# A change to a kernel

A Trainium2 kernel in Tile. Each change is traced through the code before it is run; then its result is given, and at the end why.

## The inputs

From the reference program:

~~~python
D_MODEL = 1024
BATCH = 1
SEQ = 512
DEPTH = 1
DEC_BATCH = 1
DEC_SEQ = 2048
PAST_LEN = 128
N_HEADS = 8
QK_NOPE = 64
QK_ROPE = 32
V_DIM = 64
Q_RANK = 256
KV_RANK = 128
ATTN_W = N_HEADS * V_DIM
Q_BLOCK = 128
ROPE_THETA = 10000.0
SSM_W = D_MODEL // 2
SSM_GROUP = 16
SSM_GROUPS = SSM_W // SSM_GROUP
SSM_STATE = 64
N_DIR = 2
DT_MIN = 1e-3
DT_MAX = 1e-1
IN_W = Q_RANK + KV_RANK + QK_ROPE + SSM_W
MIX_W = ATTN_W + SSM_W
D_FF = 4 * D_MODEL
EPS = 1e-6
kernel_name = "hymba_s5_mla_encoder"
_first_inputs = setup_inputs
_narrow_inputs = setup_inputs
~~~

The reference program's inputs, by name, type and shape:

~~~text
x_prompt: float32 [1, 512, 1024]
x_sample: float32 [1, 2048, 1024]
norm1_g: float32 [1, 1024]
w_in: float32 [1, 1024, 928]
q_norm_g: float32 [1, 256]
w_uq: float32 [1, 256, 768]
kv_norm_g: float32 [1, 128]
w_ukv: float32 [1, 128, 1024]
lam_re: float32 [1, 2, 32, 64]
lam_im: float32 [1, 2, 32, 64]
log_dt: float32 [1, 2, 32]
b_re: float32 [1, 2, 32, 64, 16]
b_im: float32 [1, 2, 32, 64, 16]
c_re: float32 [1, 2, 32, 16, 64]
c_im: float32 [1, 2, 32, 16, 64]
d_skip: float32 [1, 512]
w_glu: float32 [1, 512, 512]
b_glu: float32 [1, 512]
attn_out_g: float32 [1, 512]
ssm_out_g: float32 [1, 512]
w_out: float32 [1, 1024, 1024]
norm2_g: float32 [1, 1024]
w_mlp1: float32 [1, 1024, 4096]
w_mlp2: float32 [1, 4096, 1024]
final_g: float32 [1024]
~~~

## The kernel

This version passes the check below. Parts that the changes do not touch are left out, as marked.

~~~python
from contextlib import ExitStack
import numpy as np
import concourse.bass as bass
import concourse.tile as tile
from concourse import mybir
F32 = mybir.dt.float32
F32R = mybir.dt.float32r
AF = mybir.ActivationFunctionType
ALU = mybir.AluOpType
AX = mybir.AxisListType
PSUM = bass.MemoryType.PSUM
D = 1024
TP, TS = 512, 2048
T = TP + TS
NB = T // 512
H = 8
G = 32
EPS = 1e-6
SCALE = 1.0 / float(np.sqrt(96.0))
NJ = 322
FF = 4096
NG = 2
ENG = mybir.EngineType
ATT_COST = 1.2
MANUAL = (ENG.PE, ENG.Activation, ENG.DVE, ENG.Pool, ENG.SP)
def order(n):
    return np.arange(n).reshape(n // 8, 8).T.reshape(-1)
def result(gen):
    while True:
        try:
            next(gen)
        except StopIteration as e:
            return e.value
class Weights:
    DMA, HI, LO = 6, 3, 2
    def __init__(self, build, pool, raw_pool, srcs):
        self.build, self.pool, self.raw_pool, self.srcs = build, pool, raw_pool, srcs
        self.raw, self.tiles = {}, {}
        self.n = [0, 0, 0]
        self.used = 0
    def pump(self):
        b = self.build
        lim = [min(self.used + k + 1, len(self.srcs)) for k in (self.DMA, self.HI, self.LO)]
        for i in range(self.n[2], lim[2]):
            self.cast(i)
            wh, wl = self.tiles[i]
            b.lo(wl, self.raw.pop(i), wh, self.srcs[i][1])
            self.n[2] = i + 1
        for i in range(self.n[1], lim[1]):
            self.cast(i)
        for i in range(self.n[0], lim[0]):
            self.load(i)
    def cast(self, i):
        if i < self.n[1]:
            return
        self.load(i)
        wh = self.pool.tile([128, 4, 128], F32R, tag="wh", name="wh")
        wl = self.pool.tile([128, 4, 128], F32R, tag="wl", name="wl")
        self.build.hi(wh, self.raw[i])
        self.tiles[i] = (wh, wl)
        self.n[1] = i + 1
    def load(self, i):
        if i < self.n[0]:
            return
        raw = self.raw_pool.tile([128, 4, 128], F32, tag="wr", name="wr")
        self.build.dma(raw, self.srcs[i][0])
        self.raw[i] = raw
        self.n[0] = i + 1
    def take(self):
        self.pump()
        self.used += 1
        return self.tiles.pop(self.used - 1)
class Build:
    def __init__(self, tc, ins, outs):
        self.tc, self.nc, self.i, self.o = tc, tc.nc, ins, outs
    def dma(self, out, in_):
        self.nc.sync.dma_start(out=out, in_=in_)
    def hi(self, out, in_, **kw):
        self.nc.scalar.activation(out, in_, AF.Copy, **kw)
    def lo(self, out, in_, hi, eng=None):
        (eng or self.nc.vector).tensor_tensor(out, in_, hi.bitcast(F32), ALU.subtract)
    def mm3(self, ps, wh, wl, xh, xl, start=True, stop=True):
        mm = self.nc.tensor.matmul
        mm(ps, wh, xh, start=start, stop=False)
        mm(ps, wh, xl, start=False, stop=False)
        mm(ps, wl, xh, start=False, stop=stop)
    def pool(self, es, side, name, bufs, psum=False):
        kw = {"space": PSUM} if psum else {}
        return es.enter_context(self.tc.tile_pool(name=name, bufs=bufs, side=side, **kw))
    def constants(self, pool):
        nc = self.nc
        self.ones = pool.tile([128, 128], F32, name="ones")
        nc.vector.memset(self.ones, 1.0)
        self.ident = pool.tile([128, 128], F32, name="ident")
        self.dma(self.ident, self.i["ident"])
        self.mhalf = pool.tile([128, 1], F32, name="mhalf")
        nc.vector.memset(self.mhalf, -0.5)
        self.gains = pool.tile([128, 36], F32, name="gains")
        self.dma(self.gains, self.i["gains"])
        gn = self.gains
        self.g1, self.g2, self.gf = gn[:, 0:8], gn[:, 8:16], gn[:, 16:24]
        self.gm, self.gq, self.gkv = gn[:, 24:32], gn[:, 32:34], gn[:, 34:35]
    def rstd(self, sq, dim, ps_pool, sp, ptag):
        nc = self.nc
        n = sq.shape[-1] // 128
        st = ps_pool.tile([128, n], F32, tag=ptag, name="stat")
        for j in range(n):
            nc.tensor.matmul(st[:, j:j + 1], sq[:, 128 * j:128 * j + 128], self.ones[:, 0:1], start=True, stop=True)
        c = sp.tile([128, n], F32, tag="stcol", name="stcol")
        nc.vector.tensor_scalar(c, st, 1.0 / dim, EPS, ALU.mult, ALU.add)
        yield
        nc.gpsimd.tensor_tensor(c, c, self.mhalf[:, 0:1].to_broadcast([128, n]), ALU.pow)
        yield
        yield
        r = ps_pool.tile([128, 128 * n], F32, tag=ptag, name="rstd")
        for j in range(n):
            nc.tensor.matmul(r[:, 128 * j:128 * j + 128], c[:, j:j + 1].to_broadcast([128, 128]), self.ident,
                             start=True, stop=True)
        return r
    def load_w(self, pool, raw_pool, name, nk, cols, step):
        wh = pool.tile([128, nk, cols], F32R, name=name + "h")
        wl = pool.tile([128, nk, cols], F32R, name=name + "l")
        for k in range(0, nk, step):
            raw = raw_pool.tile([128, step, cols], F32, tag="wraw", name="wraw")
            self.dma(raw, self.i[name][:, k:k + step])
            self.hi(wh[:, k:k + step], raw)
            self.lo(wl[:, k:k + step], raw, wh[:, k:k + step])
        return wh, wl
    def split_x(self, x, xh, xl, k):
        self.hi(xh[:, k], x, scale=self.g1[:, k:k + 1])
        self.nc.vector.scalar_tensor_tensor(xl[:, k], x, self.g1[:, k:k + 1], xh[:, k].bitcast(F32),
                                            ALU.mult, ALU.subtract)
    def ssum(self, x, n, sp, tag):
        nc = self.nc
        w = x.shape[-1]
        sq = sp.tile([128, n, w], F32, tag=tag, name=tag)
        for k in range(n):
            nc.scalar.activation(sq[:, k], x[:, k], AF.Square)
        m = n
        while m > 1:
            m //= 2
            nc.gpsimd.tensor_tensor(sq[:, 0:m], sq[:, 0:m], sq[:, m:2 * m], ALU.add)
        return sq[:, 0]
    def project_in(self, es, name, tiles, nt, xbufs, hbufs, stats, cost):
        nc = self.nc
        S = "right"
        wp = self.pool(es, S, name + "w", 1)
        rp = self.pool(es, S, name + "r", 2)
        xr = self.pool(es, S, name + "x", xbufs)
        xp = self.pool(es, S, name + "h", hbufs)
        op = self.pool(es, S, name + "o", 3)
        pm = self.pool(es, S, name + "p", 3 if stats else 2, True)
        if stats:
            sp = self.pool(es, S, name + "s", 1)
            pst = self.pool(es, S, name + "q", 1, True)
        wh, wl = self.load_w(wp, rp, name, 8, tiles[-1][0] + tiles[-1][1], 1)
        yield 0.0
        for t0 in range(0, T, nt):
            b = t0 // 512
            o_ = slice(t0 % 512, t0 % 512 + nt)
            xh, xl = [], []
            if stats:
                x = xr.tile([128, 8, nt], F32, tag="x", name="x")
                for k in range(0, 8, 4):
                    self.dma(x[:, k:k + 4], self.i["xT"][:, k:k + 4, t0:t0 + nt])
                xs = [x[:, k] for k in range(8)]
            else:
                xs = []
                for k in range(0, 8, 2):
                    x = xr.tile([128, 2, nt], F32, tag="x", name="x")
                    self.dma(x, self.i["xT"][:, k:k + 2, t0:t0 + nt])
                    xs += [x[:, 0], x[:, 1]]
            for k in range(8):
                h_ = xp.tile([128, nt], F32R, tag="xh", name="xh")
                l_ = xp.tile([128, nt], F32R, tag="xl", name="xl")
                self.hi(h_, xs[k], scale=self.g1[:, k:k + 1])
                nc.vector.scalar_tensor_tensor(l_, xs[k], self.g1[:, k:k + 1], h_.bitcast(F32),
                                               ALU.mult, ALU.subtract)
                xh.append(h_)
# ... lines 180 to 183 left out
            for c0, mm, store in tiles:
                ps = pm.tile([128, nt], F32, tag="mm", name="mm")
# ... lines 186 to 188 left out
                o = op.tile([128, nt], F32, tag="o", name="o")
# ... lines 190 to 192 left out
    def store_u(self, m):
        def store(t0, o):
            if t0 < TP:
                d = self.uT[m][:, t0 // 64:(t0 + o.shape[1]) // 64, 0:64]
                j = 64
            else:
                d = self.uT[m][:, (t0 - TP) // 256:(t0 - TP + o.shape[1]) // 256, 64:320]
                j = 256
            self.dma(d, o.rearrange("p (t j) -> p t j", j=j))
        return store
    def store_c(self, m, mm):
        def store(t0, o):
            c = t0 % 512
            self.dma(self.cT[t0 // 512][m, 0:mm, c:c + o.shape[1]], o)
        return store
    def phase_qkv(self, es):
        tc, nc = self.tc, self.nc
        S = "right"
# ... lines 211 to 218 left out
        def norm_split(src, n, gains, dim, tag):
            c = sp.tile([128, n, 512], F32, tag="c" + tag, name="c" + tag)
            self.dma(c, src.rearrange("m p t -> p m t"))
            sq = self.ssum(c, n, sp, "sq")
            r = result(self.rstd(sq, dim, pm, sp, "mm"))
            ch = sp.tile([128, n, 512], F32R, tag="ch" + tag, name="ch" + tag)
            cl = sp.tile([128, n, 512], F32R, tag="cl" + tag, name="cl" + tag)
            for k in range(n):
                nc.vector.scalar_tensor_tensor(c[:, k], c[:, k], gains[:, k:k + 1], r, ALU.mult, ALU.mult)
                self.hi(ch[:, k], c[:, k])
                self.lo(cl[:, k], c[:, k], ch[:, k])
            return ch, cl
        def put(ps, store):
            o = op.tile([128, 2, 512], F32R, tag="qk", name="qk")
            self.hi(o[:, 0], ps)
            self.lo(o[:, 1], ps, o[:, 0])
            store(o.bitcast(F32))
        for b in range(NB):
            tok = slice(b * 512, (b + 1) * 512)
            cq_t = sp.tile([128, 512], F32, tag="cos", name="cos")
            sn_t = sp.tile([128, 512], F32, tag="sin", name="sin")
            sk_t = sp.tile([64, 512], F32, tag="sik", name="sik")
# ... lines 241 to 245 left out
            kr = sp.tile([64, 512], F32, tag="kr", name="kr")
            self.dma(kr, self.cT[b][3, 0:64])
            t1 = sp.tile([32, 512], F32, tag="t1", name="t1")
            t2 = sp.tile([32, 512], F32, tag="t2", name="t2")
# ... lines 250 to 252 left out
            ko = op.tile([32, 2, 512], F32R, tag="qk", name="kro")
# ... lines 254 to 257 left out
            for m in range(4):
                ps = pm.tile([128, 512], F32, tag="mm", name="mm")
                self.mm3(ps, kvh[:, 0, cols(m)], kvl[:, 0, cols(m)], ckh[:, 0], ckl[:, 0])
                def store(o, m=m):
                    self.dma(self.Ks[b][2 * m:2 * m + 2], o)
                put(ps, store)
                yield 1.2
            for t in range(4):
                ps = pm.tile([128, 512], F32, tag="mm", name="mm")
                tt = slice(t * 128, (t + 1) * 128)
                self.mm3(ps, ckh[:, 0, tt], ckl[:, 0, tt], kvh[:, 0, 512:], kvl[:, 0, 512:])
                vo = op.tile([128, 4, 4, 64], F32R, tag="qk", name="vo")
# ... lines 270 to 275 left out
            for m in (4, 5, 0, 1, 2, 3):
                ps = pm.tile([128, 512], F32, tag="mm", name="mm")
# ... lines 278 to 280 left out
                    def store(o, m=m):
                        self.dma(self.Qs[b][2 * m:2 * m + 2, 0:64], o)
                    put(ps, store)
                else:
                    c_ = sp.tile([128, 512], F32, tag=f"rc{m}", name=f"rc{m}")
                    s_ = sp.tile([128, 512], F32, tag=f"rs{m}", name=f"rs{m}")
# ... lines 287 to 294 left out
                            def store(o, r_=r_):
                                self.dma(self.Qs[b][:, 64 + 16 * r_:80 + 16 * r_], o)
                            put(c_, store)
                yield 2.0
    def cmul(self, outr, outi, ar, ai, br, bi, t, engs, conj=False):
        e1, e2 = engs
        t1, t2 = t
        e1.tensor_tensor(t1, ar, br, ALU.mult)
        e2.tensor_tensor(t2, ai, bi, ALU.mult)
        e1.tensor_tensor(outr, t1, t2, ALU.add if conj else ALU.subtract)
        e2.tensor_tensor(t1, ai, br, ALU.mult)
        e1.tensor_tensor(t2, ar, bi, ALU.mult)
        e2.tensor_tensor(outi, t1, t2, ALU.subtract if conj else ALU.add)
    def ssm_prep(self, kp, tp):
        nc = self.nc
        V, S = nc.vector, nc.scalar
        def t32(name, pool=tp, n=32):
            return pool.tile([128, n], F32, name=name)
        par = tp.tile([128, 3, 32], F32, name="par")
# ... lines 314 to 330 left out
        V.scalar_tensor_tensor(r, q, -c3, r, ALU.mult, ALU.add)
        V.tensor_scalar(r, r, 3.1415925, -3.1415925, ALU.min, ALU.max)
        sn, cs = t32("sn"), t32("cs")
        S.activation(sn, r, AF.Sin)
# ... lines 335 to 337 left out
        P = tp.tile([128, 2, 32, 9], F32, name="P")
        tm = tp.tile([128, 2, 32, 16], F32, name="tm")
# ... lines 340 to 351 left out
        e8 = tp.tile([128, 2, 32], F32, name="e8")
        ca, sa = cs, sn
        for s in range(3):
            t1 = t32("sqa")
            dst_c, dst_s = (e8[:, 0], e8[:, 1]) if s == 2 else (t32(f"c{s}"), t32(f"s{s}"))
            V.tensor_tensor(t1, sa, sa, ALU.mult)
            V.tensor_tensor(dst_c, ca, ca, ALU.mult)
# ... lines 359 to 361 left out
        self.r8 = kp.tile([128, 32], F32, name="r8")
# ... lines 363 to 365 left out
        self.pin = kp.tile([128, 2, 32, 8], F32, name="pin")
        pw = tp.tile([128, 2, 32, 8], F32, name="pw")
# ... lines 368 to 371 left out
        self.pout = kp.tile([128, 2, 32, 8], F32, name="pout")
# ... lines 373 to 382 left out
        bf = tp.tile([128, 2, 32], F32, name="bf")
# ... lines 384 to 386 left out
        B = tp.tile([128, 2, 32, 16], F32, name="B")
        self.dma(B, self.i["Bm"])
        self.bb = kp.tile([128, 2, 32, 16], F32, name="bb")
# ... lines 390 to 392 left out
        self.C = kp.tile([128, 2, 32, 16], F32, name="C")
        self.dma(self.C, self.i["Cm"])
        self.nCi = kp.tile([128, 32, 16], F32, name="nCi")
        V.tensor_scalar(self.nCi, self.C[:, 1], -1.0, None, ALU.mult)
        self.Cz = kp.tile([128, 2, 32, 2, 16], F32, name="Cz")
# ... lines 398 to 402 left out
        self.Dc = kp.tile([128, 32], F32, name="Dc")
        self.dma(self.Dc, self.i["Dm"])
        self.mask = kp.tile([128, NJ], F32, name="mask")
        self.dma(self.mask, self.i["mask"])
        self.Es = kp.tile([128, 2, 32, 32], F32, name="Es")
        self.Ek = kp.tile([128, 4, 3, 32], F32, name="Ek")
        E, te = self.Es, tp.tile([128, 2, 32, 16], F32, name="te")
        st_ = tp.tile([128, 2, 32], F32, name="step")
# ... lines 411 to 415 left out
        while w < 512:
            if w < 32:
                bc = lambda c: st_[:, c].unsqueeze(2).to_broadcast([128, 32, w])
                self.cmul(E[:, 0, :, w:2 * w], E[:, 1, :, w:2 * w], E[:, 0, :, 0:w], E[:, 1, :, 0:w],
                          bc(0), bc(1), (te[:, 0, :, 0:w], te[:, 1, :, 0:w]), (V, nc.gpsimd))
            else:
                n = {32: 0, 64: 1, 128: 2, 256: 3}[w]
                V.tensor_copy(self.Ek[:, n, 0:2], st_)
                V.tensor_scalar(self.Ek[:, n, 2], st_[:, 1], -1.0, None, ALU.mult)
            t1, nx = t32("sqe"), tp.tile([128, 2, 32], F32, tag="nx", name="nx")
# ... lines 426 to 432 left out
    def ssm(self, es):
        tc, nc = self.tc, self.nc
        V, S, GP = nc.vector, nc.scalar, nc.gpsimd
        L = "left"
# ... lines 437 to 442 left out
        NU = 2
        Ub = [bp.tile([128, NJ], F32, name=f"U{n}") for n in range(NU)]
# ... lines 445 to 447 left out
        def prep(gb):
            gs = slice(NG * gb, NG * gb + NG)
            shp = [128, NG, 8, 16]
            tm = bp.tile([128, 2, NG, 8, 16], F32, tag="tm", name="tm")
            bh = lambda x: x.unsqueeze(3).to_broadcast(shp)
            bt = lambda x: x.unsqueeze(2).to_broadcast(shp)
            M = bp.tile([128, 2, NG, 8, 16], F32, tag="M", name="M")
            self.cmul(M[:, 0], M[:, 1], bh(self.pin[:, 0, gs]), bh(self.pin[:, 1, gs]),
                      bt(self.bb[:, 0, gs]), bt(self.bb[:, 1, gs]), (tm[:, 0], tm[:, 1]), (GP, GP))
            O = bp.tile([128, 2, NG, 8, 16], F32, tag="O", name="O")
# ... lines 458 to 466 left out
            Oh = wp.tile([128, 2, NG, 128], F32R, tag="Oh", name="Oh")
            Ol = wp.tile([128, 2, NG, 128], F32R, tag="Ol", name="Ol")
# ... lines 469 to 471 left out
            dd = bp.tile([128, NG, 16], F32, tag="dd", name="dd")
            V.tensor_tensor(dd, self.ident[:, 0:16].unsqueeze(1).to_broadcast([128, NG, 16]),
                            self.Dc[:, gs].unsqueeze(2).to_broadcast([128, NG, 16]), ALU.mult)
            ws = bp.tile([128, NG, 2, 16], F32, tag="ws", name="ws")
            kw = ps_y.tile([128, NG, 2, 16], F32, tag="y", name="kw")
# ... lines 477 to 485 left out
            W = self.Wd[gb]
# ... lines 487 to 490 left out
            Tr = bp.tile([128, NG, 128], F32, tag="Tr", name="Tr")
# ... lines 492 to 495 left out
            Th = wp.tile([128, NG, 128], F32R, tag="Th", name="Th")
            Tl = wp.tile([128, NG, 128], F32R, tag="Tl", name="Tl")
            self.hi(Th, Tr)
            self.lo(Tl, Tr, Th, GP)
            Mh = wp.tile([128, 2, NG, 128], F32R, tag="Mh", name="Mh")
            Ml = wp.tile([128, 2, NG, 128], F32R, tag="Ml", name="Ml")
            tr = ps_y.tile([128, 2, NG, 128], F32, tag="y", name="tr")
# ... lines 503 to 508 left out
        def front(gg):
            U = Ub[gg % NU]
# ... lines 511 to 514 left out
            Uh = gp.tile([128, NJ], F32R, tag="Uh", name="Uh")
            Ul = gp.tile([128, NJ], F32R, tag="Ul", name="Ul")
            self.hi(Uh, U)
            self.lo(Ul, U, Uh, GP)
            E = gp.tile([128, 3, NJ], F32, tag="E", name="E")
            GP.tensor_copy(E[:, 0:2, 0:32], self.Es[:, :, gg])
            te = bp.tile([128, 2, 2, 128], F32, tag="te", name="te")
            for n, w in enumerate((32, 64, 128, 256)):
                k = min(w, NJ - w)
                er, ei, en = (self.Ek[:, n, c, gg:gg + 1] for c in range(3))
                S.activation(te[:, 1, 0, 0:k], E[:, 1, 0:k], AF.Copy, scale=en)
# ... lines 526 to 529 left out
            dec = ps_d.tile([128, NJ], F32, tag="dec", name="dec")
            S.activation(dec, self.mask, AF.Copy, scale=self.r8[:, gg:gg + 1])
            return Uh, Ul, E, dec
        def core(gg, ws, fr):
# ... lines 534 to 538 left out
            St = ps_s.tile([128, 2, 512], F32, tag="S", name="S")
# ... lines 540 to 542 left out
            r1 = gp.tile([128, 2, NJ], F32, tag="r1", name="r1")
# ... lines 544 to 552 left out
            for c in (1, 0):
                f_, e_ = slice(c * NJ, c * NJ + NJ), c * NJ + NJ
                back = slice(e_ - 1, c * NJ - 1 if c else None, -1)
                V.tensor_tensor_scan(Yf[64:128, back], dec[64:128, ::-1], rf[64:128, back], 0.0,
                                     ALU.mult, ALU.add)
            Yv = Yf[:, 1:2 * NJ + 1].rearrange("p (c j) -> p c j", c=2)
            x1 = gp.tile([128, 2, NJ], F32, tag="x1", name="x1", bufs=1)
# ... lines 560 to 562 left out
            Xh = gp.tile([128, 2, NJ], F32R, tag="Xh", name="Xh")
            Xl = gp.tile([128, 2, NJ], F32R, tag="Xl", name="Xl")
            self.hi(Xh, Yv)
            self.lo(Xl, Yv, Xh)
            yp = ps_y.tile([128, NJ], F32, tag="y", name="yp")
# ... lines 568 to 570 left out
            ge = gp.tile([128, NJ], F32, tag="ge", name="ge")
# ... lines 572 to 586 left out
    def glu(self, es):
        tc, nc = self.tc, self.nc
        L = "left"
# ... lines 590 to 595 left out
        bg = wp.tile([128, 2, 4], F32, name="bg")
        self.dma(bg[:, 0], self.i["b_glu"])
        nc.vector.tensor_scalar(bg[:, 1], bg[:, 0], 0.5, None, ALU.mult)
        for b in range(NB):
            g = gp.tile([128, 4, 512], F32, tag="g", name="g")
            for m in range(4):
                gv = g[:, m].rearrange("p (t j) -> p t j", j=(64 if b == 0 else 256))
                for t in range(8 if b == 0 else 2):
                    tt, cols = (t, slice(0, 64)) if b == 0 else (2 * b - 2 + t, slice(64, 320))
                    self.dma(gv[:, t], self.gT[m][:, 7 - tt, cols])
            gh = gp.tile([128, 4, 512], F32R, tag="gh", name="gh")
            gl = gp.tile([128, 4, 512], F32R, tag="gl", name="gl")
            self.hi(gh, g)
            self.lo(gl, g, gh)
            for m in range(4):
                c = slice(128 * m, 128 * m + 128)
                ps = pm.tile([128, 512], F32, tag="mm", name="mm")
                for k in range(4):
                    self.mm3(ps, wh[:, k, c], wl[:, k, c], gh[:, k], gl[:, k], k == 0, k == 3)
                th = op.tile([128, 512], F32, tag="th", name="th")
                nc.scalar.activation(th, ps, AF.Tanh, scale=0.5, bias=bg[:, 1, m:m + 1])
                nc.vector.tensor_scalar(th, th, 0.5, 0.5, ALU.mult, ALU.add)
                so = op.tile([128, 512], F32, tag="so", name="so")
# ... lines 619 to 621 left out
    def attention(self, es):
        tc, nc = self.tc, self.nc
        V, S, GP, PE = nc.vector, nc.scalar, nc.gpsimd, nc.tensor
        R = "right"
# ... lines 626 to 632 left out
        Vt = [cp.tile([128, 16, 3, 64], F32R, name=f"V{n}") for n in range(2)]
        Kt = [cp.tile([97, 2, TS], F32R, name=f"K{n}") for n in range(2)]
        onesel = cp.tile([128, 2, 128], F32, name="onesel")
        for e in range(2):
            V.memset(onesel[:, e, 64 * (1 - e):64 * (1 - e) + 64], 1.0)
            V.memset(onesel[:, e, 64 * e:64 * e + 64], 0.0)
            V.tensor_copy(Vt[e][:, :, 0 if e else 2], self.ones[:, 0:64].unsqueeze(1).to_broadcast([128, 16, 64]))
            V.tensor_copy(Kt[e][96:97, 0], self.ones[96:97, 0:1].to_broadcast([1, TS]))
        prompt = [[(2 * p + e, 0, 512 * p, 4) for e in range(2)] for p in range(H // 2)]
        sample = [[(h, b, 0, 16) for b in qb] for qb in ((1, 2), (3, 4)) for h in range(H)]
        def load_k(h, kb, c0):
            c = slice(c0, c0 + 512)
            self.dma(Kt[h % 2][0:64, :, c].bitcast(F32), self.Ks[kb][h])
            self.dma(Kt[h % 2][64:96, :, c].bitcast(F32), self.Kr[kb])
        def load_v(h, kb, c0):
            e = h % 2
            self.dma(Vt[e][:, c0 // 128:c0 // 128 + 4, e:e + 2].bitcast(F32),
                     self.Vs[kb][:, :, h].rearrange("t p d -> p t d"))
        def load_q(job):
            q = qp.tile([97, 2, 1024], F32R, tag="q", name="q")
            for i, (h, b, _, _) in enumerate(job):
                self.dma(q[0:96, :, i * 512:i * 512 + 512].bitcast(F32), self.Qs[b][h])
            return q
        def load(job):
            h = job[0][0]
            load_k(h, 1, 0)
            q = load_q(job)
            for i in range(1, 4):
                load_k(h, 1 + i, 512 * i)
            return q
        def load_vs(job):
            for i in range(4):
                load_v(job[0][0], 1 + i, 512 * i)
        def maxpass(job, q):
            mx = ep.tile([128, 8, 4], F32, tag="mx", name="mx")
            nc_ = job[0][3] // 4
            for i in range(8):
                h, _, c0, _ = job[i // 4]
                for c in range(nc_):
                    ps = ps_m.tile([128, 512], F32, tag="m", name="m")
# ... lines 673 to 676 left out
            if nc_ > 1:
                m1 = ep.tile([128, 8], F32, tag="m1", name="m1")
                V.tensor_reduce(m1, mx, AX.X, ALU.max)
            else:
                m1 = mx[:, :, 0]
            yield
            ps = ps_m.tile([128, 512], F32, tag="m", name="mt")
            PE.transpose(ps[0:8, 0:128], m1, self.ident)
            nm = ep.tile([8, 128], F32R, tag="nm", name="nm")
# ... lines 686 to 689 left out
            def __init__(self, key, q, i):
                self.h, self.b, self.c0, self.n = key
                self.e, self.q, self.qs = self.h % 2, q, slice(512 * i, 512 * i + 512)
                self.prev = self.acc = self.A = None
        late, ready = [], []
        st = {"n": 0, "open": None, "fin": None, "free": -1, "done": 0}
        def tick(a=None, i=0):
            st["n"] += 1
            n = st["n"]
            if a is not None:
                k, q = Kt[a.e], a.q
                ks = slice(a.c0 + i * 128, a.c0 + (i + 1) * 128)
                ps = ps_s.tile([128, 512], F32, tag="s", name="s")
                PE.matmul(ps, k[0:96, 1, ks], q[0:96, 0, a.qs], start=True, stop=False)
                PE.matmul(ps, k[0:96, 0, ks], q[0:96, 1, a.qs], start=False, stop=False)
                PE.matmul(ps, k[0:97, 0, ks], q[0:97, 0, a.qs], start=False, stop=True)
                ph = pp.tile([128, 512], F32R, tag="ph", name="ph")
                pl = pp.tile([128, 512], F32R, tag="pl", name="pl")
                S.activation(ps, ps, AF.Exp, scale=SCALE)
                self.hi(ph, ps)
            yield
            if st["fin"] is not None:
                finish(st["fin"])
                st["fin"], st["open"], st["free"] = None, None, n
            for _ in range(2):
                if not ready or ready[0][0] >= n:
                    break
                _, o, j, h_, l_ = ready[0]
                if st["open"] is not o:
                    if st["open"] is not None or st["free"] >= n:
                        break
                    st["open"] = o
                    o.A = ps_a.tile([128, 512], F32, tag="A", name="A")
                    o.B = ps_a.tile([128, 512], F32, tag="B", name="B")
                ready.pop(0)
                v, t = Vt[o.e], o.c0 // 128 + j
                vb = v[:, t, 0:2] if o.e else v[:, t, 1:3]
                PE.matmul(o.A, v[:, t, o.e:o.e + 2].rearrange("p a d -> p (a d)"), h_,
                          start=(j == 0), stop=(j == o.n - 1))
                PE.matmul(o.B, vb.rearrange("p a d -> p (a d)"), l_, start=(j == 0), stop=False)
                if j == o.n - 1:
                    st["fin"] = o
                    break
            while late:
                o, j, ps_, h_, l_ = late.pop(0)
                self.lo(l_, ps_, h_)
                if j == 0:
                    o.prev = h_
                elif j == 1:
                    o.acc = ep.tile([128, 512], F32, tag="acc", name="acc", bufs=2)
                    GP.tensor_tensor(o.acc, o.prev.bitcast(F32), h_.bitcast(F32), ALU.add)
                else:
                    GP.tensor_tensor(o.acc, o.acc, h_.bitcast(F32), ALU.add)
                ready.append((n, o, j, h_, l_))
            if a is not None:
                late.append((a, i, ps, ph, pl))
        def finish(a):
            e = a.e
            PE.matmul(a.B, onesel[:, e], a.acc, start=False, stop=True)
            o_ = slice(64 * e, 64 * e + 64)
            x_ = slice(64 * (1 - e), 64 * (1 - e) + 64)
            al = ep.tile([128, 512], F32, tag="al", name="al")
            bt = ep.tile([128, 512], F32, tag="bt", name="bt")
            S.activation(al[o_], a.A[x_], AF.Copy)
            S.activation(bt, a.B, AF.Copy)
            V.tensor_tensor(al[o_], a.A[o_], al[o_], ALU.add)
            GP.tensor_tensor(al[o_], bt[o_], al[o_], ALU.add)
            self.dma(self.aT[a.b][64 * e:64 * e + 64, a.h // 2], al[o_])
            self.dma(self.sums[a.b][a.h:a.h + 1], bt[64 * (1 - e):64 * (1 - e) + 1])
            st["done"] += 1
            if st["done"] in (H, 3 * H, 5 * H):
                self.flags.add(f"att{st['done'] // (2 * H)}")
        def flush():
            while late or ready or st["fin"] is not None:
                result(tick())
                yield 0.6
        def run(job, q, nx, nq, late_v, begin):
            n, done = 2 * job[0][3], 0
            mp = maxpass(nx, nq) if nx else None
            n_max = 2 + 2 * nx[0][3] if nx else 0
            halves = [Half(key, q, i) for i, key in enumerate(job)]
            for s in range(n):
                if s == 6 and late_v:
                    load_vs(nx)
                t = tick(halves[s // job[0][3]], s % job[0][3])
                for x in (0.5, 1):
                    next(t, None)
                    while mp and done * (n - 2 - begin) < n_max * (s + x - begin):
                        next(mp, None)
                        done += 1
                    yield ATT_COST / 2
            for _ in mp or ():
                pass
        for h in range(H):
            load_k(h, 0, 512 * (h // 2))
        qs = {0: load_q(prompt[0])}
        for h in range(H):
            load_v(h, 0, 512 * (h // 2))
        jobs = prompt + sample
        np_ = len(prompt)
        result(maxpass(jobs[0], qs[0]))
        for j, job in enumerate(jobs):
            if j == np_:
                yield from flush()
                qs[j] = load(job)
                load_vs(job)
                result(maxpass(job, qs[j]))
                yield "manual"
            nx = jobs[j + 1] if j + 1 not in (np_, len(jobs)) else None
            if nx:
                qs[j + 1] = load(nx) if j >= np_ else load_q(nx)
            yield from run(job, qs.pop(j), nx, qs.get(j + 1), nx and j >= np_, 5 if j >= np_ else 0)
        yield from flush()
    def split(self, dst_h, dst_l, src, eng=None):
        self.hi(dst_h, src)
        self.lo(dst_l, src, dst_h, eng)
    def norm(self, xs, dim, pp):
        acc = self.mt.tile([128, 512], F32, tag="acc", name="acc", bufs=1)
        for k, x in enumerate(xs):
            self.add_square(acc, x, k)
            yield
        yield
        return (yield from self.rstd(acc, dim, pp, self.mt, "p"))
    def add_square(self, acc, x, k):
        if k == 0:
            self.nc.scalar.activation(acc, x, AF.Square)
            return
        t = self.mt.tile([128, 512], F32, tag="sq", name="sq", bufs=2)
        self.nc.scalar.activation(t, x, AF.Square)
        self.nc.gpsimd.tensor_tensor(acc, acc, t, ALU.add)
    def mlp_pre(self, b, hx, pp, wo):
        nc = self.nc
        V, S, GP = nc.vector, nc.scalar, nc.gpsimd
        tok = slice(b * 512, (b + 1) * 512)
        x = hx.tile([128, 8, 512], F32, tag="xa", name="xa")
        h = hx.tile([128, 8, 512], F32R, tag="h", name="h")
        l = hx.tile([128, 8, 512], F32R, tag="l", name="l")
        self.dma(x[:, 4:8], self.sT[b])
        cs = self.mt.tile([128, 8, 4], F32, tag="cs", name="cs", bufs=1)
        self.dma(cs, self.sums[b].rearrange("h (p c) -> p h c", c=4))
        self.dma(x[:, 0:4], self.aT[b])
        yield
        yield
        yield
        V.reciprocal(cs, cs)
        dr = self.tc.dram_tile([8, 512], F32, name=f"rsum{b}")
        self.dma(dr.rearrange("h (p c) -> p h c", c=4), cs)
        wo.pump()
        def scale(ks, r):
            prev = None
            for k in ks:
                V.scalar_tensor_tensor(x[:, k], x[:, k], self.gm[:, k:k + 1], r, ALU.mult, ALU.mult)
                self.hi(h[:, k], x[:, k])
                if prev is not None:
                    self.lo(l[:, prev], x[:, prev], h[:, prev])
                prev = k
                yield
            self.lo(l[:, prev], x[:, prev], h[:, prev])
        def rows():
            for k in range(4):
                rr = self.mt.tile([128, 512], F32, tag="rr", name="rr", bufs=2)
                for e in range(2):
                    self.dma(rr[64 * e:64 * e + 64], dr[2 * k + e:2 * k + e + 1].to_broadcast([64, 512]))
                yield rr
        rs = rows()
        r = yield from self.norm([x[:, k] for k in range(4, 8)], 512, pp)
        rr = [next(rs), next(rs)]
        yield from scale(range(4, 8), r)
        for k in range(4):
            GP.tensor_tensor(x[:, k], x[:, k], rr[k], ALU.mult)
            nx = next(rs, None)
            if nx is not None:
                rr.append(nx)
            yield
        r = yield from self.norm([x[:, k] for k in range(4)], 512, pp)
        yield from scale(range(4), r)
        for k in range(0, 8, 2):
            self.dma(x[:, k:k + 2], self.i["xT"][:, k:k + 2, tok])
        acc = self.mt.tile([128, 512], F32, tag="acc", name="acc", bufs=1)
        for m in range(8):
            ps = pp.tile([128, 512], F32, tag="p", name="ps")
            for k0 in (4, 0):
                wh, wl = wo.take()
                for k in range(4):
                    self.mm3(ps, wh[:, k], wl[:, k], h[:, k0 + k], l[:, k0 + k],
                             k0 == 4 and k == 0, k0 == 0 and k == 3)
                    if k % 2:
                        yield
            V.tensor_tensor(x[:, m], ps, x[:, m], ALU.add)
            self.add_square(acc, x[:, m], m)
        yield
        yield
        r = yield from self.rstd(acc, D, pp, self.mt, "p")
        h = hx.tile([128, 8, 512], F32R, tag="h", name="h")
        l = hx.tile([128, 8, 512], F32R, tag="l", name="l")
        prev = None
        for k in range(8):
            t = self.mt.tile([128, 512], F32, tag="sq", name="t", bufs=2)
            V.scalar_tensor_tensor(t, x[:, k], self.g2[:, k:k + 1], r, ALU.mult, ALU.mult)
            self.hi(h[:, k], t)
            self.lo(l[:, k], t, h[:, k])
            yield
        self.streams[b] = (h, l, x)
    def mlp(self, b, side):
        nc = self.nc
        V, S, GP = nc.vector, nc.scalar, nc.gpsimd
        hs, ls, xa = self.streams[b]
        later = []
        todo = None
        def step():
            nonlocal todo
            due = later[:]
            later.clear()
            for f in due:
                f()
            if todo is None:
                todo = side()
            if todo is not None:
                next(todo, None)
        def hidden():
            ps = self.mp.tile([128, 512], F32, tag="p", name="ps")
            for k0 in (0, 4):
                wh, wl = self.ws.take()
                for k in range(4):
                    self.mm3(ps, wh[:, k], wl[:, k], hs[:, k0 + k], ls[:, k0 + k],
                             k0 == 0 and k == 0, k0 == 4 and k == 3)
                    if k % 2 and k0 + k < 7:
                        step()
                    yield 0.64
            t = self.mt.tile([128, 512], F32, tag="t", name="t", bufs=2)
            S.activation(t, ps, AF.Relu)
            S.activation(t, t, AF.Square)
            zh = self.mz.tile([128, 512], F32R, tag="zh", name="zh")
            zl = self.mz.tile([128, 512], F32R, tag="zl", name="zl")
            self.hi(zh, t)
            later.append(lambda: self.lo(zl, t, zh))
            step()
            return zh, zl
        def project(zs, final):
            for m0 in (0, 4):
                ws = [self.ws.take() for _ in range(2)]
                for m in range(4):
                    ps = self.mp.tile([128, 512], F32, tag="p", name="ps")
                    for j, ((wh, wl), (zh, zl)) in enumerate(zip(ws, zs)):
                        self.mm3(ps, wh[:, m], wl[:, m], zh, zl, j == 0, j == 1)
                        yield 0.64
                    V.tensor_tensor(xa[:, m0 + m], ps, xa[:, m0 + m], ALU.add)
                    if final is not None:
                        self.add_square(final, xa[:, m0 + m], m0 + m)
                    step()
        zs = []
        nf = FF // 128
        for f in range(nf):
            z = yield from hidden()
            zs.append(z)
            if f % 2 == 0 and f:
                yield from project(zs[f - 2:f], None)
        while todo is not None and next(todo, todo) is not todo:
            yield 1.28
        acc = self.mt.tile([128, 512], F32, tag="acc", name="acc", bufs=1)
        yield from project(zs[nf - 2:nf], acc)
        self.sq = acc
    def mlp_tail(self, b, pp):
        xa = self.streams[b][2]
        yield
        r = yield from self.rstd(self.sq, D, pp, self.mt, "p")
        yield
        for k in range(8):
            self.nc.vector.scalar_tensor_tensor(xa[:, k], xa[:, k], self.gf[:, k:k + 1], r, ALU.mult, ALU.mult)
            if k % 2:
                self.dma(self.o["yT"][:, k - 1:k + 1, b * 512:(b + 1) * 512], xa[:, k - 1:k + 1])
            yield
    def w_list(self, kind):
        P, V = self.nc.gpsimd, self.nc.vector
        if kind == "out":
            return [(self.i["w_out"][m][:, k:k + 4], V) for m in range(8) for k in (4, 0)]
        out = []
        nf = FF // 128
        for f in range(nf):
            out += [(self.i["w1"][f][:, k:k + 4], P) for k in (0, 4)]
            if f % 2 == 0 and f or f == nf - 1:
                f0 = f - 1 if f == nf - 1 else f - 2
                out += [(self.i["w2"][f0 + j][:, k:k + 4], V) for k in (0, 4) for j in range(2)]
        return out
    def mlps(self):
        yield "manual"
        self.streams = {}
        with ExitStack() as es, ExitStack() as es_r:
            L = "left"
            self.mt = self.pool(es, L, "mt", 1)
            self.mz = self.pool(es, L, "mz", 3)
            mw = self.pool(es, L, "mw", 6)
            mr = self.pool(es, L, "mr", 5)
            mp = self.mp = self.pool(es, L, "mp", 2, True)
            hl = self.pool(es, L, "hl", 1)
            lists = [self.w_list(k) for k in ("out", "mlp", "out", "mlp", "mlp", "mlp", "mlp")]
            self.ws = Weights(self, mw, mr, [w for l in lists for w in l])
            hr = wo = None
            def costed(gen):
                for _ in gen:
                    yield 1.28
            def sides(b):
                nonlocal hr, wo
                if hr is None:
                    if "attend" not in self.flags or b != 1:
                        return None
                    hr = self.pool(es_r, "right", "hr", 1)
                    wp = self.pool(es_r, "right", "wo", 5)
                    rp = self.pool(es_r, "right", "wor", 5)
                    self.mp = self.pool(es_r, "right", "mpr", 6, True)
                    wo = Weights(self, wp, rp, self.w_list("out") * 3)
                def gen():
                    if b > 1:
                        yield from self.mlp_tail(b - 1, mp)
                        yield from (None for _ in range(40))
                    if b + 1 < NB:
                        yield from self.mlp_pre(b + 1, hr if b % 2 else hl, mp, wo)
                return gen()
            for b in range(NB):
                if b < 2:
                    yield f"att{b}"
                    yield from costed(self.mlp_pre(b, hl, mp, self.ws))
                elif b not in self.streams:
                    yield "attend"
                    yield from costed(sides(b - 1))
                yield from self.mlp(b, lambda b=b: sides(b))
                if b == 0 or b == NB - 1:
                    yield from costed(self.mlp_tail(b, mp))
    def scratch(self):
        tc = self.tc
        d = tc.dram_tile
        self.uT = [d([128, 8, 320], F32, name=f"uT{m}") for m in range(4)]
        self.gT = [d([128, 8, 320], F32, name=f"gT{m}") for m in range(4)]
        self.Ks = [d([H, 64, 2, 512], F32, name=f"Ks{b}") for b in range(NB)]
        self.Qs = [d([H, 96, 2, 512], F32, name=f"Qs{b}") for b in range(NB)]
        self.Kr = [d([32, 2, 512], F32, name=f"Kr{b}") for b in range(NB)]
        self.Vs = [d([4, 128, 8, 128], F32, name=f"Vs{b}") for b in range(NB)]
        self.Wd = [d([NG, 16, 15, 16], F32, name=f"Wd{g}") for g in range(G // NG)]
        self.cT = [d([4, 128, 512], F32, name=f"cT{b}") for b in range(NB)]
        self.aT = [d([128, 4, 512], F32, name=f"aT{b}") for b in range(NB)]
        self.sT = [d([128, 4, 512], F32, name=f"sT{b}") for b in range(NB)]
        self.sums = [d([8, 512], F32, name=f"sum{b}") for b in range(NB)]
    def left(self, upto):
        with ExitStack() as keep:
            kp = self.pool(keep, "left", "sk", 1)
            self.rs1 = kp.tile([128, NB, 512], F32, name="rs1")
            with ExitStack() as es:
                yield from self.ssm_prep(kp, self.pool(es, "left", "st", 1))
            yield "u01"
            with ExitStack() as es:
                yield from self.ssm(es)
            yield "proj"
        self.flags.add("ssm")
        with ExitStack() as es:
            yield from self.glu(es)
        if upto < 4:
            return
        yield from self.mlps()
    def right(self, upto):
        u = [self.store_u(m) for m in range(4)]
        c = [self.store_c(m, mm) for m, mm in enumerate((128, 128, 128, 64))]
        with ExitStack() as es:
            yield from self.project_in(es, "w_u", [(0, 128, u[0]), (128, 128, u[1])], 512, 2, 10, True, 5.2)
        self.flags.add("u01")
        with ExitStack() as es:
            tiles = [(0, 128, u[2]), (128, 128, u[3]), (256, 128, c[0]), (384, 128, c[1]),
                     (512, 128, c[2]), (640, 64, c[3])]
            yield from self.project_in(es, "w_r", tiles, 256, 3, 12, False, 5.2)
        self.flags |= {"u23", "proj"}
        with ExitStack() as es:
            yield from self.phase_qkv(es)
        if upto < 3:
            return
        yield "ssm"
        with ExitStack() as es:
            yield from self.attention(es)
        self.flags.add("attend")
    def run(self, upto=99):
        self.scratch()
        self.flags = set()
        with ExitStack() as root:
            self.constants(self.pool(root, "left", "const", 1))
            threads = [self.left(upto), self.right(upto)]
            state = drive([[0.0, i, g, None] for i, g in enumerate(threads)], self.flags)
            if state:
                self.flags.add("manual")
                with self.tc.manual_schedule(engines=set(MANUAL)):
                    drive(state, self.flags)
def drive(state, flags):
    while state:
        ready = [s for s in state if s[3] is None or s[3] in flags]
        if not ready:
            break
        s = min(ready, key=lambda s: s[:2])
        if s[3] is not None:
            s[0] = max(s[0], max(o[0] for o in state))
            s[3] = None
            continue
        try:
            r = next(s[2])
        except StopIteration:
            state.remove(s)
            continue
        if isinstance(r, str):
            s[3] = r
        else:
            s[0] += r or 0.0
    return state
def layouts(inputs):
    f = {k: np.asarray(v) for k, v in inputs.items()}
    A = np.ascontiguousarray
    xs = [f["x_prompt"][0][order(TP)], f["x_sample"][0][order(TS)]]
    x = np.concatenate(xs, 0)
    d = {}
    d["xT"] = A(x.T.reshape(8, 128, T).transpose(1, 0, 2))
    w = f["w_in"][0].reshape(8, 128, 928).transpose(1, 0, 2)
    d["w_u"] = A(w[:, :, 416:672])
    kr = w[:, :, 384:416]
# ... lines 1108 to 1121 left out
    d["cosT"] = A(np.tile(cos, (8, 1)))
    d["sinT"] = A(np.tile(sin, (8, 1)))
# ... lines 1124 to 1140 left out
    d["w_out"] = A(f["w_out"][0].reshape(8, 128, 8, 128).transpose(2, 1, 0, 3))
    d["w1"] = A(f["w_mlp1"][0].reshape(8, 128, 32, 128).transpose(2, 1, 0, 3))
    d["w2"] = A(f["w_mlp2"][0].reshape(32, 128, 8, 128))
    return d
def finish(yT):
    y = np.asarray(yT).transpose(1, 0, 2).reshape(D, T).T
    outs = []
    for y_, n in ((y[:TP], TP), (y[TP:], TS)):
        o = np.empty((1, n, D), np.float32)
        o[0, order(n)] = y_
        outs.append(o)
    return tuple(outs)
def kernel(**inputs):
    import concourse.bacc as bacc
    from concourse.bass_utils import run_bass_kernel_spmd
    nc = bacc.Bacc("TRN2", target_bir_lowering=False, num_devices=1)
    arrays = layouts(inputs)
    ins = {k: nc.dram_tensor(k, v.shape, mybir.dt.from_np(v.dtype), kind="ExternalInput").ap()
           for k, v in arrays.items()}
    outs = {"yT": nc.dram_tensor("yT", (128, 8, T), F32, kind="ExternalOutput").ap()}
    with tile.TileContext(nc, schedule_with_timeline_sim=True) as tc:
        Build(tc, ins, outs).run()
    r = run_bass_kernel_spmd(nc, [arrays], core_ids=[0])
    return finish(r.results[0]["yT"])
~~~

## The check

Each version is built for the chip and then run in the instruction-level simulator with its race detector on. The run must end, and the outputs must be finite and agree with the reference within bounds. A version can fail by a data race, a semaphore race, a deadlock, NaN or inf, wrong values, a read of memory that it has not written, or a refusal by the build. The simulator fills memory that was never written with NaN and refuses most reads of bytes that still belong to an earlier tile. Tile gives a tile its slot at its first write; tiles of one tag take their slots in the order in which the code first writes them, while other ready work may be reordered; a deadlock over slots is found when the kernel is built.

## Change 1, to the kernel above

~~~diff
--- before.py
+++ after.py
@@ -38,6 +38,9 @@
         self.raw, self.tiles = {}, {}
         self.n = [0, 0, 0]
         self.used = 0
+    def prefetch(self):
+        for i in range(self.n[0], min(self.used + self.DMA, len(self.srcs))):
+            self.load(i)
     def pump(self):
         b = self.build
         lim = [min(self.used + k + 1, len(self.srcs)) for k in (self.DMA, self.HI, self.LO)]
@@ -828,6 +831,7 @@
         cs = self.mt.tile([128, 8, 4], F32, tag="cs", name="cs", bufs=1)
         self.dma(cs, self.sums[b].rearrange("h (p c) -> p h c", c=4))
         self.dma(x[:, 0:4], self.aT[b])
+        wo.prefetch()
         yield
         yield
         yield
@@ -922,8 +926,8 @@
             zh = self.mz.tile([128, 512], F32R, tag="zh", name="zh")
             zl = self.mz.tile([128, 512], F32R, tag="zl", name="zl")
             self.hi(zh, t)
+            step()
             later.append(lambda: self.lo(zl, t, zh))
-            step()
             return zh, zl
         def project(zs, final):
             for m0 in (0, 4):
~~~

### Trace

1. The diff, hunk by hunk.
 - `Weights.prefetch` issues `load(i)` for `i` from `n[0]` up to `used + 6`. It touches tag "wr" (5 slots in `mr` and `wor`) and the sync DMA queue.
 - `mlp_pre` calls `wo.prefetch()` after the `x[:, 0:4]` DMA, three yields before `wo.pump()`.
 - `hidden()` calls `step()` before `later.append(lambda: self.lo(zl, t, zh))`. This touches tags "zl", "zh" (3 slots) and "t" (2 slots).

2. Prefetch, first trip. For b=0, `self.ws` has used=0 and n=[0,0,0], so loads 0..5 are issued: six raw tiles on five slots. Load 5 must take the slot of raw 0, which frees after `hi` and `lo` of index 0, both emitted later by `pump`. Can that close a cycle? `hi(0)` needs load 0, ahead on the queue. `lo(0)` follows `V.reciprocal(cs, cs)`, whose DMA is also ahead. The `dr` DMA comes after load 5, but neither cast reads it.

3. Attention shares the engines in that gap. Left advances by 1.28 per yield and pumps at clock 3.84, while right advances by 0.6 and reaches about s=3. It emits `load(nx)` behind load 5, but `maxpass` of nx needs `s + x > 5`, and `load_vs` comes at s=6. The ticks before that read K and q loaded before "manual". Nothing ahead of `hi(0)` or `lo(0)` needs a transfer behind load 5, so no cycle is seen in the printed lines. The lines left out of `maxpass` do not alter when it starts.

4. The other fresh object is `wo` for b=2, run as a side of mlp(1). Between its first and fourth `next` there are three step gaps. The fullest stretch is the step at k=3, a take, the step at k0+k=5, the end step, two takes, then the step at m=0: three takes of `self.ws`. The first of these loads index u+6; the third casts at most u+5, because HI reaches used+3. So no cast ahead of wo's `hi(0)` needs a load stuck behind wo's load 5.

5. Later calls: after any `take`, n[0] = used+6 (or the list's end), so the range is empty. This holds for b=1 at the start of mlp_pre and for `wo` at used=16 and 32. After the first case the pump does lo 0..2, cast 3 and load 6, and raw 1 is already free for load 6. The prefetch adds delay only.

6. The moved `step()`. It copies `later`, clears it and calls the entries. Before, the lambda was appended first, so `lo(zl)` was emitted within the same `hidden()`. Now it waits for the next `step()`.
 - f=0: the lambda stays pending; `hidden` for f=1 calls `step()` after k=1, which emits lo of z0.
 - f=2: z1's lo is emitted in hidden(2), then `project(zs[0:2])` reads z0 and z1, both written. z2's lo comes at project's first step, and z2 is not read there.
 - f=30: `project(zs[28:30])` likewise reads written tiles, and z30's lo goes out at its first step.
 Tag "t" holds: t of f is read before t of f+1 is first written.

7. Last trip, f=31. `hidden()` runs `step()` with nothing of z31 in `later`, then appends its lambda and returns. `f % 2 == 0` is false, so no project follows. Does anything call `step()` before the final projection? `while todo is not None and next(todo, todo) is not todo` advances the side generator directly and never drains `later`. The `acc` allocation emits nothing. Then `project(zs[30:32], acc)` starts: m0=0, m=0, j=0 uses z30, and j=1 uses z31 in `self.mm3(ps, wh[:, m], wl[:, m], zh, zl, ...)`, whose second matmul is `mm(ps, wh, xl, ...)` with xl = z31's zl.

8. Who has written that zl? Its only writer is `self.lo(zl, t, zh)`, still in `later`. The first `step()` in `project` comes after all six matmuls of m=0, after the add and after `add_square`. In traced order the matmul reads a tile with no earlier write, so no dependency can lead from the subtraction to it, and a slot is given only at first write. This happens in every mlp(b), first at b=0, whatever the schedule.

9. Weighing: the six-on-five prefetch could at worst be a slot wait that the builder dislikes, but the traced order resolves it. The read of z31's `zl` ahead of its first write is certain. It should surface as a read of unwritten memory, perhaps already when the kernel is built. The forecast is failure by that read.

Verdict before the run: it reads memory that it has not written, or goes out of bounds (chance of passing: 3 in 100).

### Result

The version read memory that it had not written, or went out of bounds.

~~~text
RuntimeError: Attempt to read data for sbuf tensor zl_17436 (id: 2647) accessed memory that's potentially conflicting with
  - zl_16636 (line 927, 
~~~

## Trying a fix

Steps 7 and 8 found this fault: the unwritten `zl_17436` (id 2647) fits z31's `zl`. The cut message lists an earlier tile, `zl_16636`, whose line 927 is the `zl` allocation in `hidden()`. A repair must empty `later` before the final `project`; elsewhere the deferral holds.

~~~diff
--- before.py
+++ after.py
@@ -952,4 +952,6 @@
             yield 1.28
         acc = self.mt.tile([128, 512], F32, tag="acc", name="acc", bufs=1)
+        while later:
+            later.pop(0)()
         yield from project(zs[nf - 2:nf], acc)
         self.sq = acc
~~~

The pending `self.lo(zl, t, zh)` of f=31 is now traced before `project(zs[30:32], acc)`, so z31's `zl` gets its slot and its writer before the matmul reads it. No tile is added, and `side()` is not called an extra time. The queue order in steps 2 to 5 argues against a deadlock in the prefetch, whose six loads share five raw slots, so passing is likely. Chance of passing: 86 in 100.

The patched version passed the check.

The run confirms that draining `later` before the final `project` cures the fault; the patched version was not run on a chip. By the code, the drain adds no order beyond what the matmul needs, and any place ahead of the first read of z31's `zl`, at j=1 of m=0, would also do. Nothing of the change is given up: z31's subtraction still comes after `hidden()` returns. `wo.prefetch()` passed along with the moved `step()`, and no run tested it alone. The other calls of `project` need no mending.

## Why change 1 failed

The deciding rule comes from the code and the check's statement: a tile that a matmul multiplies by must be written, in traced order, before that matmul reads it. Before the change, `later.append(...)` stood ahead of `step()` in `hidden()`, so the drain emitted each subtraction before `hidden()` returned.

A chip would be harmed too: the matmul would multiply by bytes that are not z31's low part, since no instruction has produced them yet. The size of the error was not run.

The trace in hindsight. The forecast was right, by the right cause; steps 7 and 8 decided it.

Step 6 says that tag "t" holds, and it does: a pending lambda runs in the first `step()` of the next `hidden()`, before that t is written, or earlier still in `project`.

Steps 2 to 5 on the prefetch agree with the patched version, which keeps `wo.prefetch()` and passes: six loads on five slots did not deadlock. That run does not prove each step of the argument, and step 3 rested partly on `maxpass`, whose lines are partly left out.

To carry over. When a deferred write is queued after the drain call instead of before it, check each trip, the last one included: find the drain that lies between its append and the first read of that tile.
